# A change to a kernel

A Trainium2 kernel in raw Bass. Each change is traced through the code before it is run; then its result is given, and at the end why.

## The inputs

From the reference program:

~~~python
D_MODEL = 1024
BATCH = 1
SEQ = 2048
DEPTH = 2
DEC_BATCH = 1
DEC_SEQ = 64
PAST_LEN = 2048
CHUNK = 64
N_A_LAYERS = DEPTH // 2
N_B_LAYERS = DEPTH - N_A_LAYERS
D_RNN = D_MODEL
GATE_BLOCK = 256
N_GATE_BLOCKS = D_RNN // GATE_BLOCK
CONV_W = 4
LRU_C = 8.0
HEAD_DIM = 64
N_HEADS = D_MODEL // HEAD_DIM
N_KV = 2
GROUP = N_HEADS // N_KV
WINDOW = 128
WIN_CHUNKS = WINDOW // CHUNK
EPS = 1e-6
NEG = -1e30
kernel_name = "yoco_rglru_swa_sink_stream_step"
_drawn_inputs = setup_inputs
def setup_inputs(seed: int = 0) -> dict:
    key = jax.random.key(seed)
    ks = jax.random.split(key, 32)
    f32 = jnp.float32
    nrm = lambda k, shape, scale: jax.random.normal(k, shape, f32) * scale
    u = jax.random.uniform(ks[14], (N_A_LAYERS, D_RNN), f32, 0.9, 0.999)
    return {
        "x_prompt": nrm(ks[0], (BATCH, SEQ, D_MODEL), 1.0),
        "x_sample": nrm(ks[1], (DEC_BATCH, DEC_SEQ, D_MODEL), 1.0),
        "state_conv": nrm(ks[2], (N_A_LAYERS, DEC_BATCH, CONV_W - 1, D_RNN), 1.0),
        "state_rglru": nrm(ks[3], (N_A_LAYERS, DEC_BATCH, D_RNN), 0.5),
        "cache_k_win": nrm(ks[4], (DEC_BATCH, WINDOW, N_KV, HEAD_DIM), 1.0),
        "cache_v_win": nrm(ks[5], (DEC_BATCH, WINDOW, N_KV, HEAD_DIM), 1.0),
        "norm_a": 1.0 + nrm(ks[6], (N_A_LAYERS, D_MODEL), 0.02),
        "w_in_a": nrm(ks[7], (N_A_LAYERS, D_MODEL, 2 * D_RNN), D_MODEL ** -0.5),
        "conv_w": nrm(ks[8], (N_A_LAYERS, CONV_W, D_RNN), CONV_W ** -0.5),
        "conv_b": nrm(ks[9], (N_A_LAYERS, D_RNN), 0.02),
        "w_gate_x": nrm(ks[10], (N_A_LAYERS, N_GATE_BLOCKS, GATE_BLOCK, GATE_BLOCK), GATE_BLOCK ** -0.5),
        "b_gate_x": nrm(ks[11], (N_A_LAYERS, D_RNN), 0.02),
        "w_gate_a": nrm(ks[12], (N_A_LAYERS, N_GATE_BLOCKS, GATE_BLOCK, GATE_BLOCK), GATE_BLOCK ** -0.5),
        "b_gate_a": nrm(ks[13], (N_A_LAYERS, D_RNN), 0.02),
        "lru_lambda": jnp.log(u) - jnp.log1p(-u),
        "w_out_a": nrm(ks[15], (N_A_LAYERS, D_RNN, D_MODEL), D_RNN ** -0.5),
        "norm_kv": 1.0 + nrm(ks[16], (D_MODEL,), 0.02),
        "w_kv": nrm(ks[17], (D_MODEL, 2 * N_KV * HEAD_DIM), D_MODEL ** -0.5),
        "k_norm": 1.0 + nrm(ks[18], (HEAD_DIM,), 0.02),
        "norm_b": 1.0 + nrm(ks[19], (N_B_LAYERS, D_MODEL), 0.02),
        "w_in_b": nrm(ks[20], (N_B_LAYERS, D_MODEL, 2 * N_HEADS * HEAD_DIM), D_MODEL ** -0.5),
        "q_norm": 1.0 + nrm(ks[21], (N_B_LAYERS, HEAD_DIM), 0.02),
        "sinks": nrm(ks[22], (N_B_LAYERS, N_HEADS), 0.5),
        "w_out_b": nrm(ks[23], (N_B_LAYERS, N_HEADS * HEAD_DIM, D_MODEL), (N_HEADS * HEAD_DIM) ** -0.5),
    }
def setup_inputs(seed=0):
    import zlib
    import numpy as np
    out = dict(_drawn_inputs(seed))
    spreads = {}
    factors = {'b_gate_x': 7.186,
     'b_gate_a': 8.0,
     'norm_kv': 2.853,
     'k_norm': 2.835,
     'norm_b': 8.0,
     'q_norm': 8.0,
     'sinks': 8.0}
    for name, (base, spread) in spreads.items():
        noise = np.random.default_rng([zlib.crc32(name.encode()), seed]).standard_normal(out[name].shape)
        drawn = base * np.exp(spread * noise) if base else spread * noise
        out[name] = __import__('jax').numpy.asarray(drawn.astype(out[name].dtype))
    for name, factor in factors.items():
        out[name] = (out[name] * factor).astype(out[name].dtype)
    return out
~~~

## The kernel

This version passes the check below. Parts that the changes do not touch are left out, as marked.

~~~python
from contextlib import ExitStack
import concourse.bass as bass
from concourse import mybir
from concourse.alu_op_type import AluOpType as ALU
F32 = mybir.dt.float32
F32R = mybir.dt.float32r
ACT = mybir.ActivationFunctionType
AX = mybir.AxisListType
P = 128
D = 1024
NB = D // P
SAMPLE = 64
PROMPT = 2048
TOTAL = SAMPLE + PROMPT
WINDOW = 128
CHUNK = 64
HEAD = 64
CONV = 4
HALO = CONV - 1
EPS = 1e-6
PT = 352
PN = TOTAL // PT
RT = 264
RN = TOTAL // RT
AT = 256
AN = PROMPT // AT
NG = 4
SLOTS_A, SLOTS_B = 8, 7
UNITS_IN_A, UNITS_GATE, UNITS_KV, UNITS_OUT_A = 16, 4, 2, 8
U_A1 = 0
U_GATE = U_A1 + UNITS_IN_A
U_KV = U_GATE + UNITS_GATE
U_OUT_A = U_KV + UNITS_KV
U_B1 = U_OUT_A + UNITS_OUT_A
U_OUT_B = U_B1 + 16
UNITS = U_OUT_B + 8
LOADS = 10
STAGED = 13
class Parts:
    pass
def need(eng, sem, value):
    if isinstance(value, int) and value <= 0:
        return
    eng.wait_ge(sem, value)
# ... lines 45 to 52 left out
def known(s, low, high):
    return low <= s <= high if isinstance(s, int) else True
def cols(start, n):
    return bass.ds(start, n)
def build(nc, A):
    stack = ExitStack()
    with stack:
        def sem(name):
            return stack.enter_context(nc.semaphore(name))
        def sems(name, n):
            return [sem(f"{name}{i}") for i in range(n)]
        def tensors(where):
            def sb(name, shape, dt=F32):
                return where.enter_context(nc.sbuf_tensor(name, shape, dt))
            return sb
# ... lines 68 to 89 left out
        banks = [stack.enter_context(nc.psum_tensor(f"bank{i}", [P, 512], F32)) for i in range(4, 8)]
        s_banks = stack.enter_context(nc.psum_tensor("s_banks", [P, 4, 512], F32))
        bank = [s_banks[:, i, :] for i in range(4)] + [b[:, :] for b in banks]
        N_CONST = 2
        G_A, G_KV, G_B, B_X, B_A, LAM, CB, H0, KN, QN = range(10)
        CW = 10
# ... lines 96 to 308 left out
        m.vt_done = sem("m_vt_done")
        m.va_done = sem("m_va_done")
        m.vb_done = sem("m_vb_done")
        m.out_done = sem("m_out_done")
        m.added = sem("m_added")
        m.p_zero = sem("m_p_zero")
        m.v_zero = sem("m_v_zero")
        m.v_last_zero = sem("m_v_last_zero")
        three = ((0, 0), (0, 1), (1, 0))
        def nothing(s, j):
            pass
        def at_start(m, s):
            return m.first_weights and isinstance(s, int) and s == 0
        def raw_input(m, s, blk):
            if at_start(m, s) and blk >= 4:
                return m.x_first[:, blk - 4, :]
            return m.x[:, blk % 4, :]
        def load_input(eng, m, s, blk):
            if not at_start(m, s):
                need(eng, m.x_lo, NB * s + blk - 3)
                need(eng, m.sq_done, NB * s + blk - 3)
            eng.dma_start(raw_input(m, s, blk), m.source.rearrange("(b p) t -> p b t", p=P)[:, blk, cols(s * PT, PT)])\
               .then_inc(m.x_loaded[blk if at_start(m, s) else blk % 4], 16)
        def high_input(eng, m, s, par, blk):
            if at_start(m, s):
                eng.wait_ge(m.x_loaded[blk], 16)
            else:
                eng.wait_ge(m.x_loaded[blk % 4], 16 * (2 * s + blk // 4 + (0 if m.first_weights else 1)))
            if blk == 0:
                need(eng, m.proj_done, 2 * NB * (s - 1))
                if m.first_weights and isinstance(s, int) and s == 1:
                    eng.wait_ge(m.x_lo, NB)
            nc.scalar.activation(m.hi[par][:, blk, :], raw_input(m, s, blk), ACT.Copy,
                                 scale=vec[:, m.gain, blk:blk + 1]).then_inc(m.x_hi, 1)
        def square_input(eng, m, s, blk):
            nq, n = m.sq.shape[1], NB * s + blk
            need(eng, m.sq_added, n + 1 - nq)
            nc.scalar.activation(m.sq[:, blk % nq, :], raw_input(m, s, blk), ACT.Square).then_inc(m.sq_done, 1)
        def low_input(eng, m, s, par, blk):
            n = NB * s + blk
            eng.wait_ge(m.x_hi, n + 1)
            nc.vector.scalar_tensor_tensor(out=m.lo[par][:, blk, :], in0=raw_input(m, s, blk),
                                           scalar=vec[:, m.gain, blk:blk + 1], in1=m.hi[par][:, blk, :].bitcast(F32),
                                           op0=ALU.mult, op1=ALU.subtract).then_inc(m.x_lo, 1)
        def add_input(eng, m, s, blk):
            nq, n = m.sq.shape[1], NB * s + blk
            eng.wait_ge(m.sq_done, n + 1)
            if blk == 0:
                need(eng, m.ms_done, s)
                nc.vector.tensor_copy(m.acc[:, 0, :], m.sq[:, 0, :]).then_inc(m.sq_added, 1)
            else:
                eng.wait_ge(m.sq_added, n)
                nc.vector.tensor_tensor(m.acc[:, 0, :], m.acc[:, 0, :], m.sq[:, blk % nq, :], ALU.add)\
                  .then_inc(m.sq_added, 1)
        def run_project(eng, m, body):
            if m.first_weights and eng is not nc.scalar and eng is not nc.vector:
                body(0, 0)
            body(1, 1)
            with eng.Fori(0, (PN - 2) // 2) as i:
                body(i * 2 + 2, 0)
                body(i * 2 + 3, 1)
            body(PN, PN % 2)
        def project_sync(eng, m, starts):
            def body(s, par):
                for j in range(2 * NB):
                    gate, blk = part(m, j)
                    if isinstance(s, int) and (s, j) in starts:
                        starts[s, j]()
                    if m.first_weights and isinstance(s, int) and s == PN and j == 0:
                        eng.wait_ge(stage_stored, 32 * STAGED)
                    if isinstance(s, int) and s == PN:
                        k = j - 1 if m.heads else j
                        if next_unit(m, k) is not None:
                            load_unit(eng, next_unit(m, k), m.proj_done, 2 * NB * (PN - 1) + k + 1)
                    if isinstance(s, int) and s == 0:
                        if j % 2 == 0 and j < NB:
                            load_input(eng, m, s, j)
                        if j == 4:
                            load_unit(eng, m.unit + 1)
                        if j >= NB:
                            load_unit(eng, m.unit + 2 + j - NB)
                    elif known(s, 0, PN - 1) and j < NB:
                        load_input(eng, m, s, j)
                    if isinstance(s, int) and m.first_weights and s == 1 and j < 2 * NB - 10:
                        load_unit(eng, m.unit + 10 + j)
                    if known(s, 1, PN):
                        t = s - 1
                        if m.heads and not gate:
                            continue
                        if late(m, s, j):
                            eng.wait_ge(m.late_done, j - LATE + 1)
                        elif gate:
                            eng.wait_ge(m.silu_done, NB * t + blk + 1)
                        else:
                            eng.wait_ge(m.conv_done, NB * t + blk + 1)
                        dst = m.dst[gate].rearrange("(b p) t -> p b t", p=P)
                        if m.heads:
                            eng.dma_start(dst[:, blk, cols(t * PT, PT)], m.out[:, blk % 2, :])\
                               .then_inc(m.stored[place(m, j)], 16)
                            for q in normed_at(j):
                                eng.wait_ge(m.q_normed, NB * t + q + 1)
                                eng.dma_start(m.dst[0].rearrange("(p b) t -> p b t", p=P)[:, q, cols(t * PT, PT)], m.q[:, q, :])\
                                   .then_inc(m.stored[place(m, q)], 16)
                        elif two_pieces(m, s, gate):
                            eng.dma_start(dst[:, blk, 0:SAMPLE], m.out[:, place(m, j), 0:SAMPLE])\
                               .then_inc(m.stored[place(m, j)], 16)
                            eng.dma_start(dst[:, blk, SAMPLE:PT], m.out[:, place(m, j), SAMPLE + HALO:PT + HALO])\
                               .then_inc(m.stored[place(m, j)], 16)
                        else:
                            eng.dma_start(dst[:, blk, cols(t * PT, PT)], m.out[:, place(m, j), 0:PT])\
                               .then_inc(m.stored[place(m, j)], 16)
                        if gate and not m.heads:
                            store_halves(eng, m, s, t, blk)
                    if m.first_weights:
                        stage_store(eng, s, j)
                        stage_load(eng, s, j)
            def store_halves(eng, m, s, t, blk):
                eng.wait_ge(m.out_low, NB * t + blk + 1)
                q = blk % 2
                for half, name in ((m.out_hi, "xc_hi"), (m.out_lo, "xc_lo")):
                    dst = A[name].rearrange("(b p) t -> p b t", p=P)
                    if two_pieces(m, s, 0):
                        eng.dma_start(dst[:, blk, 0:SAMPLE], half[:, q, 0:SAMPLE].bitcast(F32)).then_inc(m.halves_stored[q], 16)
                        eng.dma_start(dst[:, blk, SAMPLE:PT], half[:, q, SAMPLE + HALO:PT + HALO].bitcast(F32))\
                           .then_inc(m.halves_stored[q], 16)
                    else:
                        eng.dma_start(dst[:, blk, cols(t * PT, PT)], half[:, q, 0:PT].bitcast(F32)).then_inc(m.halves_stored[q], 16)
            run_project(eng, m, body)
            if not m.heads:
                for q in range(2):
                    eng.wait_ge(m.halves_stored[q], halves_before(PN, q))
            for j in (0, 2, 1, 3) if not m.heads else (0, 1, NB, NB + 1):
                eng.wait_ge(m.stored[place(m, j)], stored_before(m, PN, j))
        def conv_width(s):
            return PT + HALO if isinstance(s, int) and s == 1 else PT
        LATE = NB + 2
        def late(m, s, j):
            return m.heads and isinstance(s, int) and s == PN and j >= LATE
        def project_bank(m, s, j):
            return bank[7] if late(m, s, j) else m.banks[j % 4]
        def two_pieces(m, s, gate):
            return not m.heads and not gate and isinstance(s, int) and s == 1
        def project_scalar(eng, m, after):
            def body(s, par):
                t = s - 1
                if known(s, 1, PN):
                    eng.wait_ge(m.ms_done, t + 1)
                    need(eng, m.evacuated, 2 * NB * t)
                    nc.scalar.activation(m.std[:, :], m.sum_bank[:, 0:PT], ACT.Sqrt, scale=1.0 / D,
                                         bias=eps[:, 0:1]).then_inc(m.std_done, 1)
                for j in range(2 * NB):
                    gate, at = part(m, j)
                    if known(s, 1, PN):
                        if m.heads and j < NB:
                            eng.wait_ge(m.evacuated, 2 * NB * t + j + 1)
                            need(eng, m.q2_added, NB * t + j - 1)
                            if j == 0 and isinstance(s, int) and s == 1:
                                eng.wait_ge(r.kms_done, RN)
                            nc.scalar.activation(m.q2[:, j % 2, :], m.q[:, j, :], ACT.Square)\
                              .then_inc(m.q2_done, 1)
                    blk = input_place(s, j)
                    if blk is not None:
                        if m.heads and blk == 0 and isinstance(s, int) and s == 1:
                            eng.wait_ge(r.out_done, NB * RN)
                        high_input(eng, m, s, par, blk)
                        square_input(eng, m, s, blk)
                    if known(s, 1, PN):
                        if m.heads and j == NB + 1:
                            eng.wait_ge(m.qms_done, t + 1)
                            need(eng, m.q_normed, NB * t)
                            nc.scalar.activation(m.qstd[:, :], bank[6][:, 0:PT], ACT.Sqrt,
                                                 scale=1.0 / HEAD, bias=eps[:, 0:1]).then_inc(m.qstd_done, 1)
                        if gate and not late(m, s, j):
                            eng.wait_ge(m.evacuated, 2 * NB * t + j + 1)
                            nc.scalar.activation(out_part(m, j), out_part(m, j), ACT.Silu).then_inc(m.silu_done, 1)
                    unit = project_unit(m, s, j)
                    if unit is not None:
                        high_part(eng, unit)
                    if known(s, 1, PN) and not m.heads and not gate:
                        q, width = at % 2, conv_width(s)
                        eng.wait_ge(m.conv_done, NB * t + at + 1)
                        need(eng, m.halves_stored[q], halves_before(t, at))
                        nc.scalar.activation(m.out_hi[:, q, 0:width], m.out[:, place(m, j), 0:width], ACT.Copy)\
                          .then_inc(m.out_high, 1)
                    after(s, j)
                    if late(m, s, j):
                        eng.wait_ge(m.evacuated, 2 * NB * t + j + 1)
                        need(eng, m.late_done, j - LATE)
                        nc.scalar.activation(m.late_tmp[:, :], out_part(m, j), ACT.Tanh).then_inc(m.late_tanh, 1)
            if m.first_weights:
                for blk in range(NB):
                    high_input(eng, m, 0, 0, blk)
                    if blk % 3 == 0:
                        high_part(eng, m.unit + blk // 3)
                for blk in range(NB):
                    square_input(eng, m, 0, blk)
                    if blk in (2, 5, 7):
                        high_part(eng, m.unit + (3, 4, 5)[blk // 3])
            run_project(eng, m, body)
        LW_TERMS = 8
        LW_STEPS = 5 + 2 * LW_TERMS + 4
        def decays(eng, part):
            done = (0, 5, 9, 13, 17, 21)[part]
            def step(k, op):
                op.then_inc(lw_step, 1)
                eng.wait_ge(lw_step, done + k)
            e, z, z2, acc, tmp = (lw[:, k, :] for k in (1, 2, 3, 4, 5))
            if part == 0:
                eng.wait_ge(lw_act, 2)
                step(1, nc.vector.tensor_scalar(tmp, e, 2.0, None, ALU.add))
                step(2, nc.vector.reciprocal(tmp, tmp))
                step(3, nc.vector.tensor_tensor(z, e, tmp, ALU.mult))
                step(4, nc.vector.tensor_tensor(z2, z, z, ALU.mult))
                step(5, nc.vector.memset(acc, 1.0 / (2 * LW_TERMS + 1)))
            elif part <= LW_TERMS // 2:
                for i in range(2):
                    k = LW_TERMS - 1 - 2 * (part - 1) - i
                    step(2 * i + 1, nc.vector.tensor_tensor(acc, acc, z2, ALU.mult))
                    step(2 * i + 2, nc.vector.tensor_scalar(acc, acc, 1.0 / (2 * k + 1), None, ALU.add))
            else:
                step(1, nc.vector.tensor_tensor(acc, acc, z, ALU.mult))
                step(2, nc.vector.tensor_scalar(tmp, vec[:, LAM, :], -1.0, 0.0, ALU.mult, ALU.max))
                step(3, nc.vector.scalar_tensor_tensor(out=tmp, in0=acc, scalar=2.0, in1=tmp, op0=ALU.mult,
                                                       op1=ALU.add))
                nc.vector.tensor_scalar(neg_decay[:, :], tmp, -4.0, None, ALU.mult)
                nc.vector.tensor_scalar(decay[:, :], tmp, 4.0, None, ALU.mult).then_inc(lw_step, 1)
        def out_part(m, j):
            return m.out[:, part(m, j)[1] % 2 if m.heads else place(m, j), 0:PT]
        def normed_at(j):
            return range(2 * (j - NB - 2), 2 * (j - NB - 2) + 2) if NB + 2 <= j < NB + 6 else ()
        def add_query(eng, m, t, q):
            eng.wait_ge(m.q2_done, NB * t + q + 1)
            if q == 0:
                need(eng, m.qms_done, t)
                nc.vector.tensor_copy(m.qacc[:, :], m.q2[:, 0, :]).then_inc(m.q2_added, 1)
            else:
                eng.wait_ge(m.q2_added, NB * t + q)
                nc.vector.tensor_tensor(m.qacc[:, :], m.qacc[:, :], m.q2[:, q % 2, :], ALU.add).then_inc(m.q2_added, 1)
        def invert_heads(eng, m, t):
            eng.wait_ge(m.qstd_done, t + 1)
            nc.vector.reciprocal(m.qstd[:, :], m.qstd[:, :]).then_inc(m.qrec_done, 1)
        def norm_heads(eng, m, t, j):
            for q in normed_at(j):
                eng.wait_ge(m.qrec_done, t + 1)
                nc.vector.tensor_tensor(m.q[:, q, :], m.q[:, q, :], m.qstd[:, :], ALU.mult).then_inc(m.q_normed, 1)
        def project_vector(eng, m, after):
            def continue_input(s, par, j):
                blk = input_place(s, j)
                if blk is not None:
                    low_input(eng, m, s, par, blk)
                    add_input(eng, m, s, blk)
                if m.first_weights and isinstance(s, int) and s == 1 and j + 6 < 2 * NB:
                    low_part(eng, nc.vector, m.unit + j + 6)
                after(s, j)
            def body(s, par):
                t = s - 1
                if known(s, 1, PN):
                    eng.wait_ge(m.std_done, t + 1)
                    nc.vector.reciprocal(m.std[:, :], m.std[:, :]).then_inc(m.rstd_done, 1)
                for j in range(2 * NB):
                    if known(s, 1, PN):
                        eng.wait_ge(m.rstd_done, t + 1)
                        eng.wait_ge(m.proj_done, 2 * NB * t + j + 1)
                        if late(m, s, j) and j == LATE:
                            nc.vector.tensor_scalar(m.std[:, :], m.std[:, :], 0.5, None, ALU.mult).then_inc(m.rstd_done, 1)
                            eng.wait_ge(m.rstd_done, PN + 1)
                        if part(m, j)[0]:
                            need(eng, m.stored[place(m, j)], stored_before(m, t, j))
                            dst = out_part(m, j)
                        elif m.heads:
                            dst = m.q[:, j, :]
# ... lines 580 to 653 left out
        def project_tensor(eng, m, after):
# ... lines 655 to 661 left out
            def body(s, par):
# ... lines 663 to 666 left out
                for j in range(2 * NB):
                    split(eng, m.unit + j)
                    if late(m, s, j) and j == LATE:
                        eng.wait_ge(r.kv_read, 2 * RN)
                    need(eng, m.evacuated, 2 * NB * t + j - (0 if late(m, s, j) and j > LATE else 3))
                    w = slot_of(m.unit + j)
                    for n, (kt, (pw, px)) in enumerate((kt, q) for kt in range(NB) for q in three):
# ... lines 674 to 688 left out
        VECTOR_UNITS = U_B1 + 2
        def staged(u):
            return U_GATE <= u < U_GATE + STAGED
        def nth_split(u):
            return u if u < U_GATE else u - STAGED
        def loaded_count(u):
            return sum(0 if v == U_GATE else 32 if staged(v) else 16 for v in range(u % LOADS, u + 1, LOADS))
# ... lines 696 to 704 left out
        def load_unit(eng, u, freed=None, count=0):
            if freed is not None:
                eng.wait_ge(freed, count)
            if u >= LOADS and (staged(u) or staged(u - LOADS)):
                eng.wait_ge(raw_loaded[u % LOADS], loaded_count(u - LOADS))
            elif u >= LOADS:
                split(eng, u - LOADS)
            if staged(u):
                for half, name in zip(slot_of(u), ("w_hi", "w_lo")):
                    eng.dma_start(half.bitcast(F32), A[name][u - U_GATE, :, :]).then_inc(raw_loaded[u % LOADS], 16)
                return
            eng.dma_start(slot_of(u)[2], A["weights"][u, :, :]).then_inc(raw_loaded[u % LOADS], 16)
        def staged_at(s, i):
            return 0 if isinstance(s, int) and s == 1 else s * 3 + (i - 5)
        def stages(s, j, first, at):
            if isinstance(s, int) and s == 1:
                return [0] if j == first else []
            return [j // 5] if known(s, 2, PN - 1) and j < 15 and j % 5 == at else []
# ... lines 723 to 729 left out
        def stage_split_high(eng, s, j):
            for i in stages(s, j, 13, 2):
                eng.wait_ge(stage_loaded, staged_at(s, i) * 16 + 16)
                nc.scalar.activation(slot_of(U_GATE)[0], slot_of(U_GATE)[2], ACT.Copy).then_inc(stage_high, 1)
        def stage_split_low(eng, s, j):
            for i in stages(s, j, 13, 2):
                eng.wait_ge(stage_high, staged_at(s, i) + 1)
                nc.gpsimd.tensor_tensor(slot_of(U_GATE)[1], slot_of(U_GATE)[2], slot_of(U_GATE)[0].bitcast(F32), ALU.subtract).then_inc(stage_low, 1)
# ... lines 738 to 752 left out
        SLOTS_IN_R = [8, 9, 10, 11] + [6, 7] + [13, 14] + list(range(6))
        SLOTS_IN_A = [15, 16] + SLOTS_IN_R[1:] + [12]
        SLOTS_IN_B = [12, 8, 9, 10, 11, 13, 14, 15] + list(range(8))
        def slot_of(u):
            if u < U_GATE:
                return slot(SLOTS_IN_A[u - U_A1], a1.extra)
            if u < U_B1:
                return slot(SLOTS_IN_R[u - U_GATE])
            return slot(SLOTS_IN_B[u - U_B1], b1.extra) if u < U_OUT_B else slot(u - U_OUT_B)
        def high_part(eng, u):
            high, _, raw = slot_of(u)
            eng.wait_ge(raw_loaded[u % LOADS], loaded_count(u))
            nc.scalar.activation(high, raw, ACT.Copy).then_inc(w_high, 1)
        def low_part(eng, ops, u):
            high, low, raw = slot_of(u)
            eng.wait_ge(w_high, nth_split(u) + 1)
            ops.tensor_tensor(low, raw, high.bitcast(F32), ALU.subtract)\
               .then_inc(w_split_first if u < VECTOR_UNITS else w_split, 1)
        def low_units(eng, first, end):
            for u in range(first, end):
                low_part(eng, nc.gpsimd, u)
        def part(m, j):
            return divmod(j, NB) if m.heads else (j % 2, j // 2)
        def place(m, j):
            gate, blk = part(m, j)
            return 2 * gate + blk % 2
        def stored_before(m, t, j):
            gate, blk = part(m, j)
            pair = blk // 2
            if not m.heads and not gate:
                pair = 2 * pair if isinstance(t, int) and t == 0 else pair + NB // 2
            return 16 * (NB // 2 * t + pair)
        def halves_before(t, blk):
            if isinstance(t, int) and t == 0:
                return 64 * (blk // 2)
            return 32 * (NB // 2 * t + NB // 2 + blk // 2)
        def input_place(s, j):
            blk = j if isinstance(s, int) and s == 0 else j - 3
            return blk if known(s, 0, PN - 1) and 0 <= blk < NB else None
# ... lines 792 to 799 left out
        def next_unit(m, j):
            if m.heads:
                return U_OUT_B + j - NB if NB <= j < 2 * NB else None
            return U_GATE + j - 1 if 2 <= j < 2 * NB - 1 else None
# ... lines 804 to 838 left out
        def back_pair(s, g):
            t, pair, lag = (s - 1, g - 2, 1) if g >= 2 else (s - 2, g + 2, 2)
            return (t, 2 * pair) if known(s, lag, RN - 1 + lag) else None
        EARLY = {(PN, 2): 0, (PN, 6): 1, (PN, 8): 2, (PN, 11): 3, (PN, 13): 4}
        def early_turn(turn, n):
            s, g = divmod(n, NG)
            turn(s, s % 2, g)
        def run_recurrent(eng, turn, done, last, after=None):
            def body(s, par):
                for g in range(NG):
                    if not (isinstance(s, int) and NG * s + g < done):
                        turn(s, par, g)
                    if after:
                        after(s, g)
            run_steps(eng, 2, RN - 2, last, body)
        def ahead(s, par, g):
            if g < NG - 1:
                return (s, g + 1) if known(s, 0, RN - 1) else None
            return (s + 1, 0) if known(s, 0, RN - 2) else None
        def queries_inputs(s, g):
            at = {(RN, 3): (0, 1), (RN + 1, 0): (2, 3, 4), (RN + 1, 1): (5, 6, 7)}
            return at.get((s, g), ()) if isinstance(s, int) else ()
        def lagged(s, par, g, d):
            if g >= d:
                return (s, par, g - d) if known(s, 0, RN - 1) else None
            return (s - 1, 1 - par, g - d + NG) if known(s, 1, RN) else None
        def store_memory(eng, t):
            eng.wait_ge(r.kv_read, 2 * (t + 1))
            eng.dma_start(A["v"][:, cols(t * RT, RT)], r.v[:, :]).then_inc(r.v_stored, 16)
            eng.wait_ge(r.k_done, t + 1)
            eng.dma_start(A["k"][:, cols(t * RT, RT)], r.k[:, :]).then_inc(r.k_stored, 16)
        def recurrent_sync(eng):
            def load_branch(s, g):
                n, q = NG * s + g, g % 2
                need(eng, r.ix_done, n - 1)
                eng.dma_start(r.xc[:, q, :, :], xc_src[:, 2 * g:2 * g + 2, cols(s * RT, RT)])\
                   .then_inc(r.xc_loaded[q], 16)
            def load_halves(s, g):
                n, q = NG * s + g, g % 2
                need(eng, r.gates_done, 4 * (n - 1))
                for dst, src in ((r.xc_hi, xc_hi_src), (r.xc_lo, xc_lo_src)):
                    eng.dma_start(dst[:, q, :, :], src[:, 2 * g:2 * g + 2, cols(s * RT, RT)])\
                       .then_inc(r.halves_loaded[q], 16)
            def load_gate(s, g):
                n, q = NG * s + g, g % 2
                need(eng, r.y_done, n - 1)
                eng.dma_start(r.sg[:, q, :, :], sga_src[:, 2 * g:2 * g + 2, cols(s * RT, RT)])\
                   .then_inc(r.sg_loaded[q], 16)
            def load_x(pair, q):
                t, blk = pair[0], pair[1] + q
                need(eng, r.x1_stored[q], 16 * (NB // 2 * t + blk // 2))
                need(eng, r.sq_done, NB * t + blk - 1)
                need(eng, r.x1_low, NB * t + blk - 1)
                eng.dma_start(r.x1[:, q, :], x_src[:, blk, cols(t * RT, RT)]).then_inc(r.x_loaded[q], 16)
            def store_x1(pair, q):
                t, blk = pair[0], pair[1] + q
                eng.wait_ge(r.resid_done, NB * t + blk + 1)
                eng.dma_start(x1_dst[:, blk, cols(t * RT, RT)], r.x1[:, q, :]).then_inc(r.x1_stored[q], 16)
            def load_next(pair, q):
                t, blk = pair[0], pair[1] + q
                if isinstance(t, int) and t == RN - 1:
                    load_unit(eng, U_B1 + (5 if blk < 2 else 6) + blk, r.out_done, NB * t + blk + 1)
# ... lines 901 to 956 left out
            def start_gates():
                eng.wait_ge(a1.ms_done, PN)
                load_gate(0, 0)
                load_gate(0, 1)
            def third():
                load_branch(0, 3)
                load_gate(0, 2)
                load_halves(1, 0)
            def fourth():
                load_branch(1, 0)
                load_gate(0, 3)
            project_sync(eng, a1, {(PN, 0): start, (PN, 1): start_gates, (PN, 4): lambda: load_halves(0, 2),
                                   (PN, 7): lambda: load_branch(0, 2), (PN, 8): lambda: load_halves(0, 3),
                                   (PN, 10): third, (PN, 12): fourth, (PN, 13): lambda: load_halves(1, 1),
                                   (PN, 15): lambda: load_halves(1, 2)})
            run_steps(eng, 2, RN - 2, RN + 2, body)
            for u in range(U_OUT_B - 2, U_OUT_B):
# ... lines 974 to 977 left out
            def one_minus(s, par, g):
                n, q = NG * s + g, g % 2
                eng.wait_ge(r.a2_done, n + 1)
                nc.vector.scalar_tensor_tensor(out=r.th[:, q, :, :], in0=r.tr[:, q, :, :], scalar=1.0,
                                               in1=r.th[:, q, :, :], op0=ALU.add, op1=ALU.mult).then_inc(r.m2_done, 1)
# ... lines 983 to 1009 left out
            def y_high(s, par, g):
                n, q = NG * s + g, g % 2
                eng.wait_ge(r.y_done, n + 1)
                need(eng, r.out_done, NB * (s - 1))
                nc.vector.tensor_copy(r.y_hi[par][:, 2 * g:2 * g + 2, :], r.th[:, q, :, :]).then_inc(r.y_high, 1)
# ... lines 1015 to 1103 left out
            def multiplier(s, par, g):
                n, q = NG * s + g, g % 2
                eng.wait_ge(r.m2_done, n + 1)
                nc.scalar.activation(r.th[:, q, :, :], r.th[:, q, :, :], ACT.Sqrt, scale=0.25).then_inc(r.mult_done, 1)
# ... lines 1108 to 1148 left out
            def after_project(s, j):
                stage_split_high(eng, s, j)
                if isinstance(s, int) and (s, j + 1) in EARLY:
                    early_turn(turn, EARLY[s, j + 1])
            def after_slot(s, g):
                for blk in queries_inputs(s, g):
                    high_input(eng, b1, 0, 0, blk)
                    square_input(eng, b1, 0, blk)
# ... lines 1157 to 1187 left out
        def key_sum(eng, t, last):
            eng.wait_ge(r.k2_done, t + 1)
            if not last:
                eng.wait_ge(r.resid_done, NB * (t + 1) + 2)
            nc.tensor.matmul(bank[5][:, 0:RT], head_ones[:, :], r.k2[:, :], start=True, stop=True)\
              .then_inc(r.kms_done, 1)
# ... lines 1194 to 1234 left out
                    mm = nc.tensor.matmul(bank[4 + blk % 2][:, 0:RT], w[pw][:, kt * P:(kt + 1) * P],
                                          (r.y_hi, r.y_lo)[px][tp][:, kt, :], start=(i == 0), stop=(i == 3 * NB - 1))
                mm.then_inc(r.out_done, 1)
            def token_sum(t):
                eng.wait_ge(r.sq_added, NB * (t + 1))
                eng.wait_ge(r.resid_done, NB * (t + 1))
                nc.tensor.matmul(bank[5][:, 0:RT], ones[:, :], r.acc[:, :], start=True, stop=True)\
                  .then_inc(r.ms_done, 1)
            def turn(s, par, g):
                pair, tail = back_pair(s, g), known(s, 2, RN + 1)
                if isinstance(s, int) and (s, g) == (0, 0):
                    eng.wait_ge(a1.std_done, PN)
                if isinstance(s, int) and (s, g) == (1, 2):
                    eng.wait_ge(a1.evacuated, 2 * NB * PN)
                if pair:
                    tp = 1 - par if g >= 2 else par
                    out(pair[0], tp, pair[1])
                    if g != 2:
                        kv(pair[0], pair[1] - 1)
                if tail and g == 2:
                    kv(s - 2, NB - 1)
                    token_sum(s - 2)
                if tail and g == 3 and known(s, 2, RN):
                    key_sum(eng, s - 2, False)
                if known(s, 0, RN - 1):
                    gates(s, g)
                if pair:
                    out(pair[0], tp, pair[1] + 1)
                    kv(pair[0], pair[1])
            def after_project(s, j):
                if isinstance(s, int) and (s, j) in EARLY:
                    early_turn(turn, EARLY[s, j])
            project_tensor(eng, a1, after_project)
            run_recurrent(eng, turn, len(EARLY), RN + 2)
            eng.wait_ge(r.gates_read, 4 * NG * RN)
        q_src = A["qn"].rearrange("(b p) t -> p b t", p=P)
        sgb_src = A["sgb"].rearrange("(b p) t -> p b t", p=P)
        k_src = A["k"].rearrange("(n d) t -> d n t", d=HEAD)
        k0_src = A["k0"].rearrange("(n d) t -> d n t", d=HEAD)
        y_dst = A["yT"].rearrange("(b p) t -> p b t", p=P)
        LAST = AN + 1
        def unit_of(s, i):
            return i if isinstance(s, int) and s == 0 else 2 + 8 * (s - 1) + i
        def units(s):
            return 2 if isinstance(s, int) and s == 0 else 8
        EARLY_UNITS = 2 * NB - LATE
        def early_unit(j):
            return (0, j - LATE) if j < LATE + 2 else (1, j - LATE - 2)
        def lagged_unit(s, par, i, d):
            if i >= d:
                return s, par, i - d
            if isinstance(s, int) and s == 0:
                return None
            return s - 1, 1 - par, units(s - 1) + i - d
        def out_bank(ts, blk):
            return bank[6] if isinstance(ts, int) and ts == AN and blk % 2 else bank[7]
        def out_block(s, i):
            if i < 2:
                return (s - 2, NB - 2 + i) if known(s, 3, LAST) else None
            return (s - 1, i - 2) if known(s, 2, LAST - 1) else None
        def attention_sync(eng):
            def tile(s, par, parts=range(4)):
                done = m.tile_loaded[par]
                if isinstance(s, int) and s == 0:
                    eng.dma_start(m.q[0][:, 0, :, :], q_src[:, :, 0:SAMPLE]).then_inc(done, 16)
                    for e in range(2):
                        half = m.k[0][e * HEAD:(e + 1) * HEAD, :, :]
                        eng.dma_start(half[:, :, 0:WINDOW], k0_src).then_inc(done, 16)
                        eng.dma_start(half[:, :, WINDOW:WINDOW + SAMPLE], k_src[:, :, 0:SAMPLE]).then_inc(done, 16)
                    eng.dma_start(m.vt[0][:, 0:WINDOW], A["v0"]).then_inc(done, 16)
                    eng.dma_start(m.vt[0][:, WINDOW:WINDOW + SAMPLE], A["v"][:, 0:SAMPLE]).then_inc(done, 16)
                    return
                at = (s - 1) * AT + SAMPLE
                if 0 in parts and not (isinstance(s, int) and s == 1):
                    need(eng, m.y_done, unit_of(s - 1, 0))
                first = isinstance(s, int) and s == 1
                w0, width = (WINDOW, AT) if first else (0, WINDOW + AT)
                for part in parts:
                    if part == 0:
                        for e in range(2):
                            eng.dma_start(m.k[par][e * HEAD:(e + 1) * HEAD, :, w0:w0 + width],
                                          k_src[:, :, cols(at - WINDOW + w0, width)]).then_inc(done, 16)
                    if part == 1:
                        eng.dma_start(m.vt[par][:, w0:w0 + width], A["v"][:, cols(at - WINDOW + w0, width)])\
                           .then_inc(done, 16)
                    for j in ((), (0,), (1, 2), (3,))[part]:
                        eng.dma_start(m.q[par][:, j, :, :], q_src[:, :, cols(at + j * CHUNK, CHUNK)])\
                           .then_inc(done, 16)
            def tile_gate(s, par):
                if isinstance(s, int) and s == 0:
                    eng.dma_start(m.sg_sample[:, :, :], sgb_src[:, :, 0:SAMPLE]).then_inc(m.sg_loaded[0], 16)
                else:
                    eng.dma_start(m.sg[par][:, :, :], sgb_src[:, :, cols((s - 1) * AT + SAMPLE, AT)])\
                       .then_inc(m.sg_loaded[par], 16)
            def store_states():
                for state, name in ((halo_sample, "conv_sample"), (halo, "conv_prompt")):
                    eng.dma_start(A[name].rearrange("(b p) t -> p b t", p=P), state[:, :, :]).then_inc(misc_stored, 16)
                eng.wait_ge(r.h_kept, NG * RN)
                eng.dma_start(A["h_prompt"], h_last[:, :]).then_inc(misc_stored, 16)
                eng.dma_start(A["h_sample"], h_sample[:, :]).then_inc(misc_stored, 16)
                eng.wait_ge(r.v_stored, 16 * RN)
                eng.wait_ge(r.k_stored, 16 * RN)
                for name, past in (("k", "k0"), ("v", "v0")):
                    eng.dma_start(A[f"{name}_prompt"], A[name][:, TOTAL - WINDOW:TOTAL]).then_inc(misc_stored, 16)
                    sample = A[f"{name}_sample"]
                    eng.dma_start(sample[:, 0:WINDOW - SAMPLE], A[past][:, SAMPLE:WINDOW]).then_inc(misc_stored, 16)
                    eng.dma_start(sample[:, WINDOW - SAMPLE:WINDOW], A[name][:, 0:SAMPLE]).then_inc(misc_stored, 16)
            def start():
                eng.wait_ge(b1.proj_done, 2 * NB * (PN - 1))
                eng.wait_ge(b1.x_lo, NB * PN)
                eng.wait_ge(b1.sq_done, NB * PN)
                for stored in b1.stored:
                    eng.wait_ge(stored, 16 * NB)
                tile(0, 0)
                tile(1, 1)
            def gate_sample():
                eng.wait_ge(b1.proj_done, 2 * NB * (PN - 1) + NB - 1)
                tile_gate(0, 0)
            def gate_first():
                eng.wait_ge(b1.qms_done, PN)
                tile_gate(1, 1)
            def unit(s, par, i):
                ob = out_block(s, i)
                if ob:
                    load_residual(*ob)
                if 1 <= i <= 4 and known(s, 1, AN - 1):
                    tile(s + 1, 1 - par, (i - 1,))
                if i == 5 and known(s, 1, AN - 1):
                    tile_gate(s + 1, 1 - par)
            def load_residual(ts, blk):
                nth = NB * (ts - 1) + blk
                need(eng, m.added, nth - 1)
                eng.dma_start(m.xres[:, blk % 2, 0:AT], x1_dst[:, blk, cols((ts - 1) * AT + SAMPLE, AT)])\
                   .then_inc(m.xres_loaded[blk % 2], 16)
            project_sync(eng, b1, {(1, 4): lambda: store_memory(eng, RN - 1), (1, 12): store_states, (PN, 0): start,
                                   (PN, 8): gate_sample, (PN, 11): gate_first, (PN, 14): lambda: tile(2, 0, (0,)),
                                   (PN, 15): lambda: tile(2, 0, (1,))})
            load_unit(eng, U_OUT_B + NB - 1, b1.proj_done, 2 * NB * PN)
            tile(2, 0, (2,))
            run_attention(eng, unit, EARLY_UNITS)
            load_residual(AN - 1, 6)
            load_residual(AN - 1, 7)
            for blk in range(NB):
                need(eng, m.added, NB * (AN - 1) + blk - 1)
                eng.dma_start(m.xres[:, blk % 2, 0:AT], x1_dst[:, blk, TOTAL - AT:TOTAL])\
                   .then_inc(m.xres_loaded[blk % 2], 16)
                eng.dma_start(m.xres[:, blk % 2, AT:AT + SAMPLE], x1_dst[:, blk, 0:SAMPLE])\
                   .then_inc(m.xres_loaded[blk % 2], 16)
            for q in range(2):
                eng.wait_ge(m.stored[q], 16 * (4 * (AN - 1) + 8))
            eng.wait_ge(misc_stored, 160)
        def run_attention(eng, unit, done):
            def body(s, par):
                for i in range(units(s)):
                    if not (isinstance(s, int) and unit_of(s, i) < done):
                        unit(s, par, i)
            for s in range(4):
                body(s, s % 2)
            with eng.Fori(0, (AN - 4) // 2) as i:
                body(i * 2 + 4, 0)
                body(i * 2 + 5, 1)
            body(AN, 0)
        def loaded(eng, s, par):
            eng.wait_ge(m.tile_loaded[par], s * 56 + (112 if par == 0 else 56))
        def valid(s, i):
            return WINDOW - CHUNK * (i // 2) if isinstance(s, int) and s == 1 and i < 4 else 0
        def attention_tensor(eng):
            def scores(s, par, i):
                u, (j, n) = unit_of(s, i), divmod(i, 2)
                if i == 0:
                    eng.wait_ge(m.k_scaled, s + 1)
                if isinstance(s, int) and s == 0:
                    eng.wait_ge(b1.evacuated, 2 * NB * (PN - 1) + LATE)
                need(eng, m.exp_done, 4 * (u - 1))
                v0 = valid(s, i)
                for e in range(2):
                    rows = slice(e * HEAD, (e + 1) * HEAD)
                    for bp in range(2):
                        blk = 4 * n + 2 * bp
                        mm = nc.tensor.matmul(s_banks[:, 2 * (i % 2) + e, bp * 192 + v0:(bp + 1) * 192],
                                              m.q[par][rows, j, blk:blk + 2, :].rearrange("p b t -> p (b t)"),
                                              m.k[par][rows, n, j * CHUNK + v0:j * CHUNK + 192],
                                              start=True, stop=True, skip_group_check=True)
                mm.then_inc(m.s_done, 1)
            def transpose_p(s, par, i):
                u = unit_of(s, i)
                eng.wait_ge(m.p_done, u + 1)
                need(eng, m.pta_done, u)
                need(eng, m.ptb_done, u)
                if i == 0:
                    eng.wait_ge(m.va_done, s + 1)
                    eng.wait_ge(m.vb_done, s + 1)
                for k in range(4):
                    nc.tensor.transpose(bank[4][:, k * P:(k + 1) * P], m.p[:, i % 2, k, 0:P], ident[:, :])
                for e in range(2):
                    last = m.p_last[:, i % 2, 2 * e:2 * e + 2, :].rearrange("p b k -> p (b k)")
                    mm = nc.tensor.transpose(bank[5][:, e * P:(e + 1) * P], last, ident[:, :])
                mm.then_inc(m.t_done, 1)
            def transpose_v(s, par):
                before = unit_of(s, 0)
                need(eng, m.pta_done, before)
                need(eng, m.ptb_done, before)
                loaded(eng, s, par)
                if isinstance(s, int) and s == 0:
                    eng.wait_ge(b1.std_done, PN)
                if isinstance(s, int) and s == 1:
                    eng.wait_ge(m.v_zero, 1)
                pairs = 2 if isinstance(s, int) and s == 0 else 5
                for k in range(min(pairs, 4)):
                    nc.tensor.transpose(bank[4][:, k * P:(k + 1) * P], m.vt[par][:, k * CHUNK:k * CHUNK + P], ident[:, :])
                k = pairs - 1
                nc.tensor.transpose(bank[5][:, 0:P], m.vt[par][:, k * CHUNK:k * CHUNK + P], ident[:, :])
                nc.tensor.transpose(bank[5][0:HEAD, P:2 * P], m.vt[par][:, pairs * CHUNK:(pairs + 1) * CHUNK], ident[:, :])\
                  .then_inc(m.vt_done, 1)
            def values(s, par, i):
                u, (j, n) = unit_of(s, i), divmod(i, 2)
                eng.wait_ge(m.pta_done, u + 1)
                eng.wait_ge(m.ptb_done, u + 1)
                eng.wait_ge(m.va_done, s + 1)
                eng.wait_ge(m.vb_done, s + 1)
                need(eng, m.y_done, u)
                if isinstance(s, int) and (s, i) == (0, 0):
                    eng.wait_ge(b1.qstd_done, PN)
                for e in range(2):
                    nc.tensor.matmul(bank[6][e * HEAD:(e + 1) * HEAD, 0:AT], m.v[par][:, j, n * HEAD:(n + 1) * HEAD],
                                     m.pt_a[:, e * AT:(e + 1) * AT], start=True, stop=False, skip_group_check=True)
                for bp in range(2):
                    for e in range(2):
                        mm = nc.tensor.matmul(bank[6][e * HEAD:(e + 1) * HEAD, bp * P:(bp + 1) * P],
                                              m.v_last[par][:, bp, j, n * HEAD:(n + 1) * HEAD],
                                              m.pt_b[:, e * P:(e + 1) * P], start=False, stop=True,
                                              skip_group_check=True)
                mm.then_inc(m.pv_done, 1)
            def output(ts, tp, blk, width):
                nth = NB * (ts - 1) + blk
                last = isinstance(ts, int) and ts == AN
                split(eng, U_OUT_B + blk)
                eng.wait_ge(m.y_low, 2 + 8 * ts)
                need(eng, m.added, nth - 1 if last and blk else nth)
                w = slot_of(U_OUT_B + blk)
                for n, (kt, (pw, px)) in enumerate((kt, c) for kt in range(NB) for c in three):
                    mm = nc.tensor.matmul(out_bank(ts, blk)[:, 0:width], w[pw][:, kt * P:(kt + 1) * P],
                                          (m.y_hi, m.y_lo)[px][tp][:, kt, 0:width], start=(n == 0),
                                          stop=(n == 3 * NB - 1))
                mm.then_inc(m.out_done, 1)
            def unit(s, par, i):
                one, two, ob = lagged_unit(s, par, i, 1), lagged_unit(s, par, i, 2), out_block(s, i)
                scores(s, par, i)
                if two:
                    values(*two)
                if one:
                    transpose_p(*one)
                if ob:
                    output(ob[0], par if i < 2 else 1 - par, ob[1], AT)
                if i == 0:
                    transpose_v(s, par)
            def after_queries(s, j):
                if isinstance(s, int) and (s, j) == (1, 0):
                    key_sum(eng, RN - 1, True)
                if late(b1, s, j):
                    es, ei = early_unit(j)
                    unit(es, es % 2, ei)
            project_tensor(eng, b1, after_queries)
            eng.wait_ge(b1.evacuated, 2 * NB * PN)
            run_attention(eng, unit, EARLY_UNITS)
            s, par = LAST, LAST % 2
            for i in range(2):
                values(*lagged_unit(s, par, i, 2))
                if i == 0:
                    transpose_p(*lagged_unit(s, par, i, 1))
                output(s - 2, par, NB - 2 + i, AT)
            for blk in range(NB):
                output(s - 1, 1 - par, blk, AT + SAMPLE)
        def attention_vector(eng):
# ... lines 1509 to 1546 left out
            def read_pt_b(s, i):
                u = unit_of(s, i)
                eng.wait_ge(m.t_done, u + 1)
                need(eng, m.pv_done, u)
                nc.vector.tensor_copy(m.pt_b[:, :], bank[5][:, 0:2 * P]).then_inc(m.ptb_done, 1)
# ... lines 1552 to 1599 left out
            def after_project(s, j):
# ... lines 1601 to 1604 left out
                if late(b1, s, j):
                    es, ei = early_unit(j)
                    unit(es, es % 2, ei)
                    eng.wait_ge(b1.late_tanh, j - LATE + 1)
                    gate = out_part(b1, j)
                    nc.vector.scalar_tensor_tensor(out=gate, in0=b1.late_tmp[:, :], scalar=1.0, in1=gate, op0=ALU.add,
# ... lines 1611 to 1622 left out
        def y_part(parts, s, par, i):
            j, n = divmod(i, 2)
            if isinstance(s, int) and s == 0:
                return parts[AN % 2][:, 4 * n:4 * n + 4, AT:AT + SAMPLE]
            return parts[par][:, 4 * n:4 * n + 4, j * CHUNK:(j + 1) * CHUNK]
        def residual_count(ts, blk):
            if isinstance(ts, int) and ts == AN:
                return 16 * (4 * (AN - 1) + 2 * (blk // 2 + 1))
            return 16 * (4 * (ts - 1) + blk // 2 + 1)
# ... lines 1632 to 1655 left out
            def read_pt_a(s, i):
                u = unit_of(s, i)
                eng.wait_ge(m.t_done, u + 1)
                need(eng, m.pv_done, u)
                nc.scalar.activation(m.pt_a[:, :], bank[4][:, :], ACT.Copy).then_inc(m.pta_done, 1)
# ... lines 1661 to 1683 left out
            def after_queries(s, j):
                if late(b1, s, j):
                    es, ei = early_unit(j)
                    unit(es, es % 2, ei)
# ... lines 1688 to 1697 left out
            def low(s, par, i):
                u, q = unit_of(s, i), i % 2
                eng.wait_ge(m.y_high, u + 1)
                nc.gpsimd.tensor_tensor(y_part(m.y_lo, s, par, i), m.y[:, q, :, :],
                                        y_part(m.y_hi, s, par, i).bitcast(F32), ALU.subtract).then_inc(m.y_low, 1)
# ... lines 1703 to 1760 left out
        def _(eng):
            eng.wait_ge(const_made, 5)
            eng.wait_ge(const_pool, 2)
            recurrent_tensor(eng)
            attention_tensor(eng)
INPUTS = {"xT": (D, TOTAL), "conv0": (D, HALO), "k0": (P, WINDOW), "v0": (P, WINDOW),
          "weights": (UNITS, P, D), "vec": (P, 16, NB), "sinks": (P, 8)}
OUTPUTS = {"yT": (D, TOTAL), "conv_prompt": (D, HALO), "conv_sample": (D, HALO), "h_prompt": (P, NB),
           "h_sample": (P, NB), "k_prompt": (P, WINDOW), "v_prompt": (P, WINDOW), "k_sample": (P, WINDOW),
           "v_sample": (P, WINDOW)}
SCRATCH = {"w_hi": (STAGED, P, D), "w_lo": (STAGED, P, D), "xc": (D, TOTAL), "xc_hi": (D, TOTAL), "xc_lo": (D, TOTAL), "sga": (D, TOTAL), "x1": (D, TOTAL), "qn": (D, TOTAL), "sgb": (D, TOTAL),
           "k": (P, TOTAL), "v": (P, TOTAL)}
def layout(inputs):
    import numpy as np
    g = {k: np.asarray(v) for k, v in inputs.items()}
    def columns(w):
        n = w.shape[1] // P
        return w.reshape(NB, P, n, P).transpose(2, 1, 0, 3).reshape(n, P, D)
# ... lines 1779 to 1785 left out
    def blocks(v):
        return v.reshape(NB, P).T
    def heads(v):
        return np.tile(np.tile(v, 2)[:, None], (1, NB))
# ... lines 1790 to 1803 left out
def program(nc):
    aps = {}
    for kind, group in (("ExternalInput", INPUTS), ("ExternalOutput", OUTPUTS), ("Internal", SCRATCH)):
        for name, shape in group.items():
            aps[name] = nc.dram_tensor(f"{name}_dram", shape, F32, kind=kind).ap()
    build(nc, aps)
# ... lines 1810 to 1819 left out
    def rows(a):
        return np.ascontiguousarray(a.T)[None, None]
    def state(a):
        return np.ascontiguousarray(a.T).reshape(1, 1, D)
    def window(a):
        return np.ascontiguousarray(a.T).reshape(1, WINDOW, 2, HEAD)
# ... lines 1826 to 1829 left out
~~~

## The check

Each version is built for the chip and then run in the instruction-level simulator with its race detector on. The run must end, and the outputs must be finite and agree with the reference within bounds. A version can fail by a data race, a semaphore race, a deadlock, NaN or inf, wrong values, a read of memory that it has not written, or a refusal by the build. The simulator fills memory that was never written with NaN and refuses most reads of bytes that still belong to an earlier tile.

## Change 1, to the kernel above

~~~diff
--- before.py
+++ after.py
@@ -441,7 +441,7 @@
                 eng.wait_ge(m.stored[place(m, j)], stored_before(m, PN, j))
         def conv_width(s):
             return PT + HALO if isinstance(s, int) and s == 1 else PT
-        LATE = NB + 2
+        LATE = NB
         def late(m, s, j):
             return m.heads and isinstance(s, int) and s == PN and j >= LATE
         def project_bank(m, s, j):
~~~

### Trace

1. The diff has one hunk: `LATE = NB + 2` becomes `LATE = NB`, 10 to 8. It feeds:
   - `late()`, and through it `project_bank` (bank[7]), the halving of `m.std`, and `late_tanh`/`late_done`
   - the wait on `b1.evacuated` in `scores`
   - `EARLY_UNITS = 2 * NB - LATE` (6 to 8), `early_unit`, and the `done` argument of each `run_attention` call

2. Projection side at s=PN. `part` is `divmod(j, 8)`, so j=8..15 are all gates. The 0.5 factor on `m.std`, written at `late(m, s, j) and j == LATE`, touches no query block, because j=0..7 come before it. The tanh form suits every gate, and the SiLU branch carries `not late(m, s, j)`, so no block is activated twice.

3. Is bank[7] free at j=8? The tensor queue waits `r.kv_read` at 2*RN when j == LATE. Each later late block waits `evacuated` at 2*NB*t + j, so the previous late block has been read. `scores` at s=0 waits for 8 evacuations of the last step, which covers every use of banks 0 to 3 by j=0..7. These PSUM reuses are ordered.

4. Store counts. Sync waits `late_done` at j-LATE+1: 1 at j=8, 3 at j=10, 8 at j=15. The vector queue has one late block for each j from 8, so the totals match. Output weights go into slot k-8 after `proj_done` for k=8..15. That is the slot unit j=k used, and LATE does not affect it.

5. Early units. `early_unit(8)`=(0,0), (9)=(0,1), (10)=(1,0), ..., (15)=(1,5). `unit_of(1, 5)` = 7, so eight units run inside the projection on the queues that call `unit(es, ...)`. `run_attention` then skips unit numbers below 8, and those queues resume at (1,6). For tensor this is consistent.

6. `values(0,0)` now runs at j=10 and waits `b1.qstd_done` at PN; scalar issues that Sqrt at its j=9. Could the head sum feeding it be queued on tensor behind something blocked? The tensor lines that issue it are left out, as are most of the attention units on vector and scalar, so this stays undecided.

7. Sync also calls `run_attention(eng, unit, EARLY_UNITS)`, but `project_sync` never calls the attention `unit`. Which loads does the skip drop? In sync's `unit`, for s=1:
   - i=1..4 issue `tile(2, 0, (i - 1,))`
   - i=5 issues `tile_gate(2, 0)`

   Before the change done=6, so i=0..3 were skipped (numbers 2..5), dropping parts 0, 1 and 2. Three fixed calls replace them: `(PN, 14): ... tile(2, 0, (0,))`, `(PN, 15): ... tile(2, 0, (1,))`, and `tile(2, 0, (2,))` after the projection. Part 3 came from i=4 and the gate from i=5.

8. With done=8 the skip covers numbers 2..7, i=0..5. The fixed calls still stop at part 2. So part 3 of tile 2 (the q DMA for j=3) and `tile_gate(2, 0)` are issued nowhere. The calls with s=2 load tile 3 and its gate.

9. Count `m.tile_loaded[0]`. Tile 0 issues 1 q, 4 k and 2 vt DMAs, 7*16 = 112. Tile 2 in full is part 0: 2 k + 0 q; part 1: 1 vt + 1 q; part 2: 2 q; part 3: 1 q. That is 7 DMAs, 112 more. `loaded` at s=2, par=0 waits for 2*56+112 = 224. The constant agrees with the old code. Now the total is 224-16 = 208.

10. Can another increment fill the missing 16? The next one on par 0 is tile 4, issued by sync at s=3 i=1 after `need(eng, m.y_done, unit_of(s - 1, 0))` with tile index 4, i.e. unit_of(3,0)=18. Tensor at s=2 i=0 calls `transpose_v(2, 0)`, whose `loaded(eng, s, par)` waits for 224. Its queue cannot go on to `values` for later units, so `pv_done` stays near 8 and `y_done` cannot reach 18. Sync already stops at tile 3's `need(y_done, 10)` or just after. The circle is closed: tensor waits on 208 for 224, and sync never reaches tile 4.

11. Does anything wrong get read first? Any consumer that waits through `loaded` for tile 2 also stalls at 208. The `scale_keys` lines are left out; if they use the same wait, the stop comes at `k_scaled` in `scores` instead. `sg_loaded[0]` is likewise one DMA short for tile 2. All of these are stalls, none a stale read.

12. Weighing: the missing part-3 load halts tensor on every schedule at tile 2. The possible ordering trouble of step 6 would also be a stall, and aliasing of early attention buffers with projection scratch cannot be judged from the printed lines. The forecast is a hang, with `m.tile_loaded[0]` stuck at 208 against a wait for 224.

Verdict before the run: it deadlocks (chance of passing: 3 in 100).

### Result

The version deadlocked.

~~~text
DeadlockException: Deadlock detected!
simulate(): machine quiescent with 19 timeline(s) still parked — deadlock:
  core 0 I-12861: parked on SemWait { wait: SyncWait { sync_type: semaphore, id: 225, ant_name: Some("m_tile_loaded0"), wait_mode: sem_ge_imm, wait_value: Some(224), wait_reg: None }, receive_overhead_ns: 7 }
  core 0 I-20796: parked on SemWait { wait: SyncWait { sync_type: semaphore, id: 231, ant_name: Some("m_k_scaled"), wait_mode: sem_ge_imm, wait_value: Some(3), wait_reg: None }, receive_overhead_ns: 12 }
  core 0 I-5469: parked on SemWait { wait: SyncWait { sync_type: semaphore, id: 245, ant_name: Some("m_y_done"), wait_mode: sem_ge_imm, wait_value: Some(10), wait_reg: None }, receive_overhead_ns: 0 }
  core 0 I-6431: parked on SemWait { wait: SyncWait { sync_type: semaphore, id: 246, ant_name: Some("m_y_high"), wait_mode: sem_ge_imm, wait_value: Some(8), wait_reg: None }, receive_overhead_ns: 35 }
[cut]
~~~

## Trying a fix

Steps 8 to 10 found it: `m_tile_loaded0` waits for 224 and gets 208. `m_k_scaled` at 3 likely waits behind it, and `m_y_done` at 10 is sync at tile 3. Two skipped loads need fixed calls: part 3 of tile 2 and `tile_gate(2, 0)`. The message is cut.

~~~diff
--- before.py
+++ after.py
@@ -1371,5 +1371,6 @@
                                    (PN, 15): lambda: tile(2, 0, (1,))})
             load_unit(eng, U_OUT_B + NB - 1, b1.proj_done, 2 * NB * PN)
-            tile(2, 0, (2,))
+            tile(2, 0, (2, 3))
+            tile_gate(2, 0)
             run_attention(eng, unit, EARLY_UNITS)
             load_residual(AN - 1, 6)
~~~

Sync issues part 3 and the gate at the place in its queue where (1, 4) and (1, 5) issued them before the change, so `m.tile_loaded[0]` reaches 112 + 112 = 224 and the gate count is whole again. No wait is dropped. The risk left is a race hidden so far: two more units now run beside the projection, and their buffers are in left-out lines. The run already got through the early units without a reported race, so a pass is likely. Chance of passing: 86 in 100.

The patched version passed the check.

The patched version passed; it was not run on a chip. This confirms the cause and both restored calls together. The gate call was not tested alone. The patch cures the fault and gives up nothing: `LATE = NB` and the eight early units stay, with no wait added.

The forecast says the failing run "already got through the early units". In `low`, a wait for `m.y_high` at 8 belongs to unit 7, the last early one, so its result was likely still missing.

## Why change 1 failed

The rule is the code's own: `loaded` fixes a cumulative target, so each DMA of the tile must be issued by some call. Before the change, done=6 protected these lines, since it left i=4 and i=5 of s=1 to sync's `unit`. A chip would hang too: the Trainium skill's page "Debugging Trainium Hangs" lists unsatisfiable semaphore waits as a cause (not run).

The trace in hindsight. The forecast was right, by the right cause. Steps 7 to 9 decided it.

Step 10 is false in "tensor waits on 208 for 224". `unit` calls `scores` before `transpose_v`, and `scores` first waits for `m.k_scaled` at s+1 = 3, a wait that the message shows parked. Step 11 had named that alternative, resting on the left-out `scale_keys`.

Step 6's doubt about `qstd_done` rested on left-out lines. The patched version keeps `LATE = NB` and passes, so that wait causes no deadlock in the simulator. The short gate load in step 11 is a second omission. The lines that wait for `sg_loaded[0]` are left out, so what it does alone is not shown. The patched version does not have it, since it calls `tile_gate(2, 0)`.

To carry over. When a constant moves units from a main loop into an early phase, list what each queue's skipped iterations did, including a load queue that never runs the early units, and recount every cumulative semaphore target against the loads that remain.
